# A change to a kernel

A Trainium2 kernel in raw Bass. Each change is traced through the code before it is run; then its result is given, and at the end why.

## The inputs

From the reference program:

~~~python
D_MODEL = 1024
BATCH = 1
SEQ = 256
DEPTH = 2
DEC_BATCH = 8
DEC_SEQ = 1
PAST_LEN = 1024
PAGE_SIZE = 128
N_EVEN = (DEPTH + 1) // 2
N_ODD = DEPTH // 2
MIX_WIDTH = D_MODEL
CONV_CH = MIX_WIDTH // 2
CONV_GROUPS = 8
CONV_W = 3
SGU_CH = MIX_WIDTH // 2
SGU_GROUPS = 4
SGU_GROUP_CH = SGU_CH // SGU_GROUPS
CHUNK = 128
N_HEADS = 16
HEAD_DIM = MIX_WIDTH // N_HEADS
N_KV_HEADS = 4
GROUP = N_HEADS // N_KV_HEADS
ROPE_DIM = HEAD_DIM // 4
ROPE_THETA = 500000.0
IDX_HEADS = 8
IDX_DIM = 64
IDX_ROPE_DIM = IDX_DIM // 4
TOPK_MAX = 256
Q_BLOCK = 64
D_FF = 256 * ((8 * D_MODEL // 3 + 255) // 256)
N_EXPERTS = 8
TOP_K = 2
D_EXPERT = D_MODEL
ALPHA = (2 * DEPTH) ** 0.25
BETA = (8 * DEPTH) ** -0.25
LN_EPS = 1e-5
EVEN_IN = 3 * CONV_CH + 2 * SGU_CH
EVEN_SPLITS = [CONV_CH, 2 * CONV_CH, 3 * CONV_CH, 3 * CONV_CH + SGU_CH]
Q_END = N_HEADS * HEAD_DIM
K_END = Q_END + N_KV_HEADS * HEAD_DIM
V_END = K_END + N_KV_HEADS * HEAD_DIM
QI_END = V_END + IDX_HEADS * IDX_DIM
~~~

The reference program's inputs, by name, type and shape:

~~~text
x_prompt: float32 [1, 256, 1024]
x_sample: float32 [8, 1, 1024]
cache_k: float32 [1, 80, 128, 4, 64]
cache_v: float32 [1, 80, 128, 4, 64]
cache_kidx: float32 [1, 80, 128, 64]
state_conv: float32 [1, 8, 2, 512]
page_table: int32 [8, 8]
ln1_g: float32 [2, 1024]
ln1_b: float32 [2, 1024]
ln2_g: float32 [2, 1024]
ln2_b: float32 [2, 1024]
w_in_even: float32 [1, 1024, 2560]
conv_w: float32 [1, 3, 512]
sgu_ln_g: float32 [1, 512]
sgu_ln_b: float32 [1, 512]
sgu_w: float32 [1, 4, 128, 128]
sgu_b: float32 [1, 4, 128]
w_out_even: float32 [1, 1024, 1024]
ffn_w1: float32 [1, 1024, 2816]
ffn_w3: float32 [1, 1024, 2816]
ffn_w2: float32 [1, 2816, 1024]
w_in_odd: float32 [1, 1024, 2120]
w_out_odd: float32 [1, 1024, 1024]
router_w: float32 [1, 1024, 8]
router_b: float32 [1, 8]
moe_w1: float32 [1, 8, 1024, 1024]
moe_w3: float32 [1, 8, 1024, 1024]
moe_w2: float32 [1, 8, 1024, 1024]
~~~

## The kernel

This version passes the check below. Parts that the changes do not touch are left out, as marked.

~~~python
from contextlib import ExitStack
import numpy as np
import concourse.bass as bass
from concourse import mybir
F32 = mybir.dt.float32
I32 = mybir.dt.int32
U32 = mybir.dt.uint32
ALU = mybir.AluOpType
ACT = mybir.ActivationFunctionType
AX = mybir.AxisListType.X
P = 128
D = 1024
KD = D // P
TP, TS = 256, 8
T = TP + TS
# ... lines 16 to 30 left out
NEG = -1e30
TAKEN = -3e38
NSLOT = 6
NB = 4
V_LN1G, V_LN1B, V_LN2G, V_LN2B, V_SG, V_SB, V_CW, NVEC = 0, 16, 32, 48, 64, 68, 72, 84
QI, KI, KK, VV, QQ = 0, 4, 5, 7, 9
ROPED = [QI, QI + 1, QI + 2, QI + 3, KI, KK, KK + 1] + [QQ + c for c in range(KD)]
class Count:
    def __init__(self, sem):
        self.sem, self.base, self.k, self.phase = sem, 0, 0, 0
    def inc(self, ins, by=1):
# ... lines 42 to 51 left out
def build(nc, x_prompt, x_sample, cache_k, cache_v, cache_kidx, state_conv, page_table,
# ... lines 53 to 57 left out
    with ctx:
        ctx.enter_context(nc.allow_non_contiguous_dma(reason="small tables and packed vectors"))
        def sb(name, shape, dt=F32):
            return ctx.enter_context(nc.sbuf_tensor(name, shape, dt))
        def sem(name):
            return ctx.enter_context(nc.semaphore(name))
# ... lines 64 to 68 left out
        hT = sb("hT", [P, KF, T])
        yT = sb("yT", [P, KD, T])
        scr = sb("scr", [P, 6144])
        cache = sb("cache", [P, 2048])
# ... lines 73 to 90 left out
        ktv = sb("ktv", [P, 2, 512])
        kvs = sb("kvs", [8, 512])
        kit = sb("kit", [P, 3, 64])
        wit = sb("wit", [P, 2, 8])
        stat = sb("stat", [P, 24])
        qiB = sb("qiB", [P, 8, 32])
        digit = sb("digit", [P, 8], I32)
        key = sb("key", [P, 4], I32)
        sst = sb("sst", [P, 8])
        lgr = sb("lgr", [P, 3, 8])
        top = sb("top", [P, 3, 8])
# ... lines 102 to 116 left out
        iotac = sb("iotac", [P, ROUNDS * CAP])
        tokg = sb("tokg", [P, ROUNDS * NE + 1, 2])
        curi = sb("curi", [P, 1], I32)
        curg = sb("curg", [P, 2])
        fin = sb("fin", [P, 3, 16])
        mx8p = sb("mx8p", [P, 8])
        ident = square[:, 0, :]
        rot = square[:, 1, :]
        swap = square[:, 2, :]
        before = square[:, 3, :]
        all1 = square[:, 4, :]
        ps = [ctx.enter_context(nc.psum_tensor(f"ps{i}", [P, 512], F32)) for i in range(8)]
        xtok = scr[:, 0:2048].rearrange("p (t d) -> p t d", t=2)
# ... lines 130 to 145 left out
        S = [scr[:, 2048 + 1024 * i:3072 + 1024 * i].rearrange("p (u h s) -> p u h s", u=2, h=2) for i in range(2)]
        PT = [scr[:, 4096 + 1024 * i:5120 + 1024 * i] for i in range(2)]
        kiraw = scr[:, 0:4096].rearrange("p (b x) -> p b x", b=TS)
        kiT = slot[0][:, :].rearrange("p (b x) -> p b x", b=TS)
        kiw = cache[:, 0:KD * 136].rearrange("p (k n) -> p k n", k=KD)
        X = cache[:, 0:1032]
        qw = cache[:, 1088:1856].rearrange("p (j b w) -> p j b w", j=2, b=TS)
# ... lines 153 to 158 stand in the diff
        eqk = slot[1][:, 2696:3728]
        maskw = yT[:, 0:2, :].rearrange("p c t -> p (c t)")[:, 0:512].rearrange("p (s m) -> p s m", s=4)
        tri = yT[:, 2, 0:256]
        wiT = yT[0:8, 3, :]
        tail = hT[:, 17:22, :].rearrange("p c t -> p (c t)")
        bdiag, dmask, lim, thr0 = tail[:, 0:128], tail[:, 128:136], tail[:, 136:137], tail[:, 137:138]
        hmask = [tail[:, 138 + 256 * i:394 + 256 * i] for i in range(2)]
# ... lines 166 to 186 left out
        group_done = sem("group_done")
        group_free = sem("group_free")
# ... lines 189 to 198 left out
        rot_done, roped, cosd = sem("rot_done"), sem("roped"), sem("cosd")
# ... lines 200 to 206 stand in the diff
        wrow_done, prep_done, qi_ready, wm_done = sem("wrow_done"), sem("prep_done"), sem("qi_ready"), sem("wm_done")
        sdots_done, srel_done, sscore_done, x_copied = sem("sdots_done"), sem("srel_done"), sem("sscore_done"), sem("x_copied")
        ge_done, tally_done, key_read = sem("ge_done"), sem("tally_done"), sem("key_read")
        qw_done = sem("qw_done")
# ... lines 211 to 217 stand in the diff
        xt_t, xt_copied, rows_stored = sem("xt_t"), sem("xt_copied"), sem("rows_stored")
# ... lines 219 to 227 left out
        dchain, tchain = sem("dchain"), sem("tchain")
# ... lines 229 to 236 left out
        G_DOWN = G_UP + 2 * KF
        G_OIN = G_DOWN + KD
# ... lines 239 to 478 left out
        def _(pe):
# ... lines 480 to 618 left out
            for i in range(2):
                for pair in range(2):
# ... lines 621 to 623 left out
                    for j in range(2):
# ... lines 625 to 630 left out
                        if c == 0:
                            pe.wait_ge(ki_in, 16 * TS)
                        if c >= 2:
                            pe.wait_ge(ki_copied, c - 1)
# ... lines 635 to 639 left out
            def rotate(n, g):
# ... lines 641 to 643 left out
                else:
                    pe.wait_ge(group_free, G_OIN + g + 1)
                if q:
                    pe.wait_ge(roped, q)
                pe.matmul(ps[4][:, 0:T], rot, hT[:, n, :], start=True, stop=True).then_inc(rot_done, 1)
                turned.append(n)
            def oin(w, j, m=P, ready=None, mid=None):
# ... lines 651 to 664 stand in the diff
                                       hT[64 * half:64 * half + 64, QI + c0 + c, P * t:P * t + P],
                                       hT[64 * half:64 * half + 64, KI, 0:L], start=True, stop=True)
                    mm.then_inc(dots_done, 1)
# ... lines 668 to 679 left out
            pe.wait_ge(group_free, G_OIN + 6)
# ... lines 681 to 684 left out
            pe.wait_ge(roped, 4)
# ... lines 686 to 734 stand in the diff
                    for t in range(2):
# ... lines 736 to 741 stand in the diff
                if jj == 0:
                    pe.wait_ge(k_in[n % 2][j], 16 * (n // 2 + 1))
                if i >= 2:
                    pe.wait_ge(k_copied, i - 1)
                for r in range(4):
                    mm = pe.transpose(ps[i % 2][:, P * r:P * r + P],
                                      kraw[n % 2][j][:, 256 * r + P * jj:256 * r + P * jj + P], ident)
                mm.then_inc(k_t, 1)
            def k_logits(n, jj):
                hf, par = n // 2, n % 2
                pe.wait_ge(k_copied, 8 * n + 4 * jj + 4)
                for j in range(4):
                    mm = pe.matmul(ps[2 + hf][32 * j:32 * j + 32, :],
                                   qw[:, jj, 2 * j + par, 16 - 16 * par:48 - 16 * par], KT[par][:, j, jj, :],
                                   start=(par == 0 and jj == 0), stop=(par == 1 and jj == 1))
                mm.then_inc(k_mm, 1)
            def logits(u):
# ... lines 759 to 768 stand in the diff
            def probs_t(u, half):
# ... lines 770 to 776 stand in the diff
                    for k in range(nb):
                        mm = pe.transpose(ps[6][:, P * (c * nb + k):P * (c * nb + k) + P],
                                          S[u % 2][:, half, c, P * k:P * k + P], ident)
                mm.then_inc(pt_done, 1)
            def values(u, half):
                t, c0 = u // 4, 2 * (u % 4)
                nb = t + 1
# ... lines 784 to 800 stand in the diff
                    for j in range(4):
                        pe.matmul(ps[2 + par][32 * j:32 * j + 32, 0:256], PTs[:, r, 32 * j:32 * j + 32],
                                  vraw[2 * j + par][:, 256 * r:256 * r + 256], start=(r == 0), stop=False)
# ... lines 804 to 861 stand in the diff
                for par in range(2):
# ... lines 863 to 870 stand in the diff
                out = ps[6][0:m, 8 * t:8 * t + 8]
# ... lines 872 to 950 left out
        def _(act):
# ... lines 952 to 969 left out
            def norm(n, dst, src, g, b, between=None):
# ... lines 971 to 973 left out
                for c in range(n):
                    cen[0] += 1
                    act.wait_ge(centred, cen[0])
                    act.activation(dst[:, c, :], src[:, c, :], ACT.Identity, scale=vec[:, g + c:g + c + 1],
                                   bias=vec[:, b + c:b + c + 1]).then_inc(x_ready, 1)
                    if between:
                        between(c)
            def silus(m):
                if m < 2:
                    act.wait_ge(fold_done, 2 * m + 1)
                    act.activation(silu[:, m, :], silu[:, m, :], ACT.Silu,
                                   bias=fc[:, 4 * m + 1:4 * m + 2]).then_inc(silu_done, 1)
# ... lines 986 to 1007 left out
            def bias_qi(i):
                act.wait_ge(fold_done, 4 + i + 1)
                act.activation(hT[:, QI + i, :], hT[:, QI + i, :], ACT.Identity,
                               bias=fc[:, 2 * i + 1:2 * i + 2]).then_inc(biased, 1)
# ... lines 1012 to 1014 left out
            def evac(i, dst):
                act.wait_ge(group_done, G_OIN + i + 1)
                act.copy(dst, ps[(G_OIN + i) % NB][:, 0:T]).then_inc(group_free, 1)
            def relus(u):
                L = P * (u // 2 + 1)
                for half in range(2):
                    v = 2 * u + half
                    act.wait_ge(dots_done, v + 1)
                    if v >= 2:
                        act.wait_ge(rel_used, v - 1)
                    src = ps[5 + half][:, :].rearrange("p (c s) -> p c s", c=2)[:, :, 0:L]
                    act.activation(rel[half][:, :, 0:L], src, ACT.Relu, scale=0.125).then_inc(rel_done, 1)
            act.wait_ge(group_free, G_OIN + 4)
            evac(4, hT[:, KI, :])
            act.wait_ge(group_done, G_OIN + 6)
            act.mul(wiT, ps[(G_OIN + 5) % NB][0:8, 0:T], 8.0 ** -0.5).then_inc(group_free, 1)
            act.wait_ge(mask_in, 48)
            act.mul(sc[:, 0, 0:P], tri[:, P:2 * P], NEG).then_inc(sc_clear, 1)
            act.mul(sc[:, 1, :], tri, NEG).then_inc(sc_clear, 1)
# ... lines 1034 to 1059 stand in the diff
                    act.copy(kit[0:8, 2, :], ps[6][0:8, 128:192]).then_inc(tok_copied, 1)
            def k_copy(n, jj, j):
                i = 8 * n + 4 * jj + j
                act.wait_ge(k_t, i + 1)
                if n >= 2:
                    act.wait_ge(k_mm, 2 * (n - 2) + jj + 1)
                act.copy(KT[n % 2][:, j, jj, :], ps[i % 2][:, :]).then_inc(k_copied, 1)
            def exps(u, half):
# ... lines 1068 to 1076 stand in the diff
                n = 256 * (u // 4 + 1)
                v = 2 * u + half
                act.wait_ge(pt_done, v + 1)
                if v >= 2:
                    act.wait_ge(o_done, v - 1)
# ... lines 1082 to 1090 stand in the diff
            k_copy(0, 0, 1)
            exps(0, 0)
            exps(0, 1)
            for u in range(4):
# ... lines 1095 to 1100 left out
                probs_by_key(u, 0)
                k_copy(u, 1, 0)
                exps(u + 1, 0)
                probs_by_key(u, 1)
                k_copy(u, 1, 1)
# ... lines 1106 to 1127 stand in the diff
            for t in range(3):
                m = P if t < 2 else 8
                for a in range(2):
                    q = 2 * t + a
                    act.wait_ge(xt_t, q + 1)
                    act.copy(xrow[0:m, t, 512 * a:512 * a + 512], ps[4 + q % 2][0:m, :]).then_inc(xt_copied, 1)
                    if q == 1:
                        act.wait_ge(route_in, 1)
                        act.activation(gate[:, 1, :], gate[:, 0, :], ACT.Exp).then_inc(gate_e, 1)
# ... lines 1137 to 1139 left out
            with act.Fori(0, n) as i:
                for m in range(KD):
                    act.wait_ge(group_done, G_MOE + i * G_EXP + m + 1)
                    act.wait_ge(group_free, G_MOE + i * G_EXP + m - 1)
                    act.activation(silug[:, m % 2, :], ps[(G_MOE + m) % NB][:, 0:CAP], ACT.Silu).then_inc(silu_done, 1)
# ... lines 1145 to 1149 left out
        def _(dve):
            V = nc.vector
            chain = Count(dchain)
            free = Count(group_free)
            norms = [0]
            def mark(ins):
                return chain.inc(ins)
            def link(ins):
                dve.wait_ge(dchain, chain.inc(ins))
# ... lines 1159 to 1199 left out
            def norm(n, src):
# ... lines 1201 to 1209 left out
                at = [mark(V.tensor_tensor(src[:, 0, :], src[:, 0, :], mean[:], ALU.subtract))]
# ... lines 1211 to 1321 left out
            def turn():
                q = ropes[0]
                n = ROPED[q]
                dve.wait_ge(rot_done, q + 1)
                link(V.tensor_tensor(var[:], ps[4][:, 0:T], rope[:, 1, :], ALU.mult))
                dve.wait_ge(cosd, q + 1)
# ... lines 1328 to 1338 stand in the diff
            raw = hT[:, QI:QI + 4, TP:T]
# ... lines 1340 to 1343 left out
            V.tensor_copy(qv[hi, 1, 0], swp[hi]).then_inc(qi_ready, 1)
            dve.wait_ge(mask_in, 48)
# ... lines 1346 to 1353 stand in the diff
                if u == 0:
                    dve.wait_ge(sc_clear, 2)
                for half in range(2):
                    v = 2 * u + half
                    dve.wait_ge(rel_done, v + 1)
                    for c in range(2):
                        wgt = wit[:, t, 2 * (c0 + c) + half:2 * (c0 + c) + half + 1]
                        ins = V.scalar_tensor_tensor(out=sc[:, t, 0:L], in0=rel[half][:, c, 0:L], scalar=wgt,
                                                     in1=sc[:, t, 0:L], op0=ALU.mult, op1=ALU.add)
                        if c == 0:
                            link(ins)
                    ins.then_inc(rel_used, 1)
                    dve.wait_ge(rel_used, v + 1)
            def select(t, rounds):
                L = P * (t + 1)
                dst = work[:, t, 0:L]
                for i in rounds:
                    src = dst if i else sc[:, t, 0:L]
                    link(V.max(out=mx8p[:], in_=src))
                    link(V.match_replace(out=dst, in_to_replace=mx8p[:], in_values=src, imm_value=TAKEN))
                if i == TOPK_P // 8 - 1:
                    link(V.scalar_tensor_tensor(out=dst, in0=dst, scalar=TAKEN / 2, in1=tri[:, 256 - L:256],
                                                op0=ALU.is_gt, op1=ALU.max))
            kx, ki, kt = key[:, 0:1], key[:, 1:2], key[:, 2:3]
            junk = SS
            def radix(s):
                thr = kt.bitcast(F32) if s else thr0
                link(V.tensor_scalar(relB[:, 0:1032], X, thr, 0.0, ALU.is_ge, ALU.add, accum_out=sst[:, 0:1]))
# ... lines 1382 to 1388 stand in the diff
                    link(V.tensor_scalar(kt, ki, 31, 0x7FFFFFFF, ALU.arith_shift_right, ALU.bitwise_and))
                    link(V.scalar_tensor_tensor(out=kx, in0=kt, scalar=-1, in1=ki, op0=ALU.bitwise_xor,
                                                op1=ALU.bitwise_xor))
                else:
                    V.tensor_scalar(ki, b, -1.0, float(1 << (28 - 4 * s)), ALU.add, ALU.mult).then_inc(key_read, 1)
                    dve.wait_ge(key_read, s)
# ... lines 1395 to 1417 stand in the diff
                    at = slice(16 + 8 * j + 4 * half, 20 + 8 * j + 4 * half)
                    ins = V.tensor_copy(qw[rows, j, :, at], q[rows])
            ins.then_inc(qw_done, 1)
            def masked_logits(u):
                t = u // 4
                L = P * (t + 1)
                if u >= 2:
                    dve.wait_ge(pt_done, 2 * (u - 1))
# ... lines 1426 to 1492 stand in the diff
                                    ps[0][:, 32 * j:32 * j + 32].rearrange("p (b g) -> p g b", b=8))
            ins.then_inc(so_done, 1)
# ... lines 1495 to 1501 left out
            dve.wait_ge(dchain, chain.k)
            V.tensor_tensor(gate[:, 0, :], top[:, :, 1], top[:, :, 0], ALU.subtract).then_inc(route_in, 1)
            for t in range(3):
                mark(V.max_index(mxi[:, t, :], top[:, t, :], lgr[:, t, :]))
            dve.wait_ge(dchain, chain.k)
# ... lines 1507 to 1645 left out
    for half in range(2):
# ... lines 1647 to 1658 left out
    for par in range(2):
# ... lines 1660 to 1687 left out
~~~

## The check

Each version is built for the chip and then run in the instruction-level simulator with its race detector on. The run must end, and the outputs must be finite and agree with the reference within bounds. A version can fail by a data race, a semaphore race, a deadlock, NaN or inf, wrong values, a read of memory that it has not written, or a refusal by the build. The simulator fills memory that was never written with NaN and refuses most reads of bytes that still belong to an earlier tile.

## Change 1, to the kernel above

~~~diff
--- before.py
+++ after.py
@@ -153,6 +153,7 @@
         relB = scr[:, 2048:3088]
         wm = scr[:, 3088:3600].rearrange("p (s m) -> p s m", s=4)
         wrow = scr[0:8, 3600:3728]
+        on = [scr[:, 256 * i:256 * i + 256] for i in range(2)]
         SS = slot[1][:, 0:1032]
         PTs = slot[1][:, 1032:2184].rearrange("p (r q) -> p r q", r=9)
         om = [slot[1][:, 2184 + 256 * i:2440 + 256 * i] for i in range(2)]
@@ -200,7 +201,8 @@
         tok_t, tok_copied = sem("tok_t"), sem("tok_copied")
         dots_done, rel_done, rel_used = sem("dots_done"), sem("rel_done"), sem("rel_used")
         sc_clear = sem("sc_clear")
-        lg_done, lg_read, exp_done, prob_done = sem("lg_done"), sem("lg_read"), sem("exp_done"), sem("prob_done")
+        lg_done, lg_read, exp_done = sem("lg_done"), sem("lg_read"), sem("exp_done")
+        on_done, ot_done, own_done, own_read = sem("on_done"), sem("ot_done"), sem("own_done"), sem("own_read")
         pt_done, pt_copied, o_done, o_copied = sem("pt_done"), sem("pt_copied"), sem("o_done"), sem("o_copied")
         idx_done, mask_in, kiw_in = sem("idx_done"), sem("mask_in"), sem("kiw_in")
         ki_in, ki_t, ki_copied = sem("ki_in"), sem("ki_t"), sem("ki_copied")
@@ -211,7 +213,7 @@
         k_in = [[sem(f"k_in{i}{j}") for j in range(4)] for i in range(2)]
         v_in = [sem(f"v_in{i}") for i in range(2)]
         k_t, k_copied, k_mm = sem("k_t"), sem("k_copied"), sem("k_mm")
-        slg_done, smax_done, sexp_done = sem("slg_done"), sem("smax_done"), sem("sexp_done")
+        smax_done, sexp_done = sem("smax_done"), sem("sexp_done")
         spt_done, spt_copied, sv_done, om_done = sem("spt_done"), sem("spt_copied"), sem("sv_done"), sem("om_done")
         so_t, so_done = sem("so_t"), sem("so_done")
         route_in, route_done, gate_e = sem("route_in"), sem("route_done"), sem("gate_e")
@@ -651,14 +653,14 @@
                 group(lambda k: w[:, k, P * j:P * j + m], x, KD, m=m, ready=ready, mid=mid)
             def tally(s):
                 pe.wait_ge(ge_done, s + 1)
-                pe.matmul(ps[7][:, 288 + s:289 + s], bdiag, sst[:, 1:2], start=True, stop=True).then_inc(tally_done, 1)
+                pe.wait_ge(mask_in, 48)
+                out = ps[7 if s < 4 else 3][:, 288 + s:289 + s]
+                pe.matmul(out, bdiag, sst[:, 1:2], start=True, stop=True).then_inc(tally_done, 1)
             def dots(u):
                 t, c0 = u // 2, 2 * (u % 2)
                 L = P * (t + 1)
                 for half in range(2):
-                    if u == 0:
-                        pe.wait_ge(x_copied, 3)
-                    else:
+                    if u:
                         pe.wait_ge(rel_done, 2 * (u - 1) + half + 1)
                     for c in range(2):
                         mm = pe.matmul(ps[5 + half][:, 256 * c:256 * c + L],
@@ -686,49 +688,57 @@
             pe.matmul(ps[7][:, 0:32].rearrange("p (c b) -> p c b", c=4), swap, hT[:, QI:QI + 4, TP:T],
                       start=True, stop=True).then_inc(prep_done, 1)
             oin(wkk, 2, mid=lambda: rotate(KK, 6))
-            pe.wait_ge(qi_ready, 1)
-            pe.wait_ge(wm_done, 1)
-            pe.wait_ge(ki_copied, TS)
             pe.wait_ge(roped, 5)
-            for half in range(2):
-                for j in range(4):
-                    pe.matmul(ps[5 + half][32 * j:32 * j + 32, :], qiB[:, 4 * half + j, :], kiT[:, 4 * half + j, :],
-                              start=True, stop=True)
-            for half in range(2):
-                for j in range(4):
-                    mm = pe.matmul(ps[7][32 * j:32 * j + 32, 256 + 8 * half:264 + 8 * half],
-                                   qiB[0:64, 4 * half + j, :], hT[0:64, KI, TP:T], start=True, stop=True)
-            mm.then_inc(sdots_done, 1)
+            dots(0)
             oin(wkk, 3, mid=lambda: rotate(KK + 1, 7))
-            pe.wait_ge(srel_done, 3)
-            for e in range(2):
+            dots(1)
+            def sample_dots():
+                pe.wait_ge(qi_ready, 1)
+                pe.wait_ge(wm_done, 1)
+                pe.wait_ge(ki_copied, TS)
+                pe.wait_ge(rel_done, 8)
                 for half in range(2):
-                    pe.matmul(ps[5 + e][:, :], wm[:, 2 * half + e, :], relB[:, 512 * half:512 * half + 512],
-                              start=(half == 0), stop=(half == 1))
-            for half in range(2):
-                mm = pe.matmul(ps[7][:, 272:280], wm[:, 2 * half, :], relB[:, 1024 + 8 * half:1032 + 8 * half],
-                               start=(half == 0), stop=(half == 1))
-            mm.then_inc(sscore_done, 1)
-            pe.wait_ge(mask_in, 48)
+                    for j in range(4):
+                        pe.matmul(ps[5 + half][32 * j:32 * j + 32, :], qiB[:, 4 * half + j, :], kiT[:, 4 * half + j, :],
+                                  start=True, stop=True)
+                for half in range(2):
+                    for j in range(4):
+                        mm = pe.matmul(ps[7][32 * j:32 * j + 32, 256 + 8 * half:264 + 8 * half],
+                                       qiB[0:64, 4 * half + j, :], hT[0:64, KI, TP:T], start=True, stop=True)
+                mm.then_inc(sdots_done, 1)
+            def sample_scores():
+                pe.wait_ge(srel_done, 3)
+                for e in range(2):
+                    for half in range(2):
+                        pe.matmul(ps[5 + e][:, :], wm[:, 2 * half + e, :], relB[:, 512 * half:512 * half + 512],
+                                  start=(half == 0), stop=(half == 1))
+                for half in range(2):
+                    mm = pe.matmul(ps[7][:, 272:280], wm[:, 2 * half, :], relB[:, 1024 + 8 * half:1032 + 8 * half],
+                                   start=(half == 0), stop=(half == 1))
+                mm.then_inc(sscore_done, 1)
             for i in range(KD):
                 if i % 4 == 0:
                     arrived(2 + i // 4, 128)
                 oin(wq[i // 4], i % 4)
                 if i:
                     rotate(QQ + i - 1, 10 + i - 1)
-                if i < 4:
-                    dots(i)
-                if i >= 2:
-                    tally(i - 2)
-                if i == 4:
+                if i < 2:
+                    dots(2 + i)
+                if i == 2:
+                    sample_dots()
+                if i == 3:
+                    sample_scores()
+                if i >= 5:
+                    tally(i - 5)
+                if i == 6:
                     pe.wait_ge(roped, 7)
                     pe.wait_ge(group_free, G_OIN + 10)
-                    pe.wait_ge(rel_done, 8)
+                    pe.wait_ge(x_copied, 3)
                     for t in range(2):
                         for c in range(4):
                             mm = pe.transpose(ps[5 + t][:, P * c:P * c + P], hT[:, KK + c, P * t:P * t + P], ident)
                     mm.then_inc(tok_t, 1)
-                if i == 5:
+                if i == 7:
                     pe.wait_ge(tok_copied, 2)
                     for c in range(4):
                         pe.transpose(ps[5][0:8, P * c:P * c + P], hT[:, KK + c, TP:T], ident)
@@ -736,6 +746,7 @@
                         pe.transpose(ps[6][:, 64 * t:64 * t + 64], hT[0:64, KI, P * t:P * t + P], square[0:64, 0, 0:64])
                     pe.transpose(ps[6][0:8, 128:192], hT[0:64, KI, TP:T], square[0:64, 0, 0:64]).then_inc(tok_t, 1)
             rotate(QQ + 7, 17)
+            tally(3)
             assert turned == ROPED, turned
             def k_unit(n, jj, j):
                 i = 8 * n + 4 * jj + j
@@ -759,10 +770,16 @@
                 t, c0 = u // 4, 2 * (u % 4)
                 L = P * (t + 1)
                 for half in range(2):
-                    if u:
-                        pe.wait_ge(lg_read, 2 * (u - 1) + half + 1)
+                    if u in (5, 7):
+                        out = ps[half]
+                        if u == 7:
+                            pe.wait_ge(lg_read, 2 * 5 + half + 1)
+                    else:
+                        out = ps[4 + half]
+                        if u:
+                            pe.wait_ge(lg_read, 2 * (u - 1 if u < 5 else 4) + half + 1)
                     for c in range(2):
-                        mm = pe.matmul(ps[4 + half][:, 256 * c:256 * c + L],
+                        mm = pe.matmul(out[:, 256 * c:256 * c + L],
                                        hT[64 * half:64 * half + 64, QQ + c0 + c, P * t:P * t + P],
                                        hT[64 * half:64 * half + 64, KK + c0 // 4, 0:L], start=True, stop=True)
                     mm.then_inc(lg_done, 1)
@@ -770,7 +787,7 @@
                 t = u // 4
                 nb = t + 1
                 v = 2 * u + half
-                pe.wait_ge(prob_done, v + 1)
+                pe.wait_ge(exp_done, v + 1)
                 if v:
                     pe.wait_ge(pt_copied, v)
                 for c in range(2):
@@ -784,17 +801,23 @@
                 v = 2 * u + half
                 pe.wait_ge(pt_copied, v + 1)
                 if v == 0:
-                    pe.wait_ge(key_read, 7)
+                    pe.wait_ge(key_read, 3)
+                    pe.wait_ge(own_read, 1)
                 if u and half == 0:
                     pe.wait_ge(o_copied, u)
                 head = 2 * (c0 // 4) + half
                 for c in range(2):
                     for k in range(nb):
-                        mm = pe.matmul(ps[7][64 * half:64 * half + 64, P * c:P * c + P],
+                        mm = pe.matmul(ps[7][:, P * c + 64 * half:P * c + 64 * half + 64],
+                                       PT[v % 2][:, P * (c * nb + k):P * (c * nb + k) + P],
                                        ktv[:, k, 256 + 64 * head:320 + 64 * head],
-                                       PT[v % 2][:, P * (c * nb + k):P * (c * nb + k) + P],
                                        start=(k == 0), stop=(k == nb - 1))
                 mm.then_inc(o_done, 1)
+            def heads_t(u):
+                pe.wait_ge(on_done, u + 1)
+                for c in range(2):
+                    mm = pe.transpose(ps[7][:, 256 + P * c:256 + P * c + P], on[u % 2][:, P * c:P * c + P], ident)
+                mm.then_inc(ot_done, 1)
             def sample_values(par):
                 pe.wait_ge(v_in[par], 64)
                 for r in range(RUN):
@@ -804,58 +827,75 @@
                 pe.matmul(ps[2 + par][:, 0:256], PTs[0:8, 8, :], kvs[0:8, 256:512],
                           start=False, stop=True).then_inc(sv_done, 1)
             pe.wait_ge(group_free, G_OOUT)
-            k_unit(0, 0, 0)
-            k_unit(0, 0, 1)
-            tally(6)
             pe.wait_ge(roped, len(ROPED))
             pe.wait_ge(tok_copied, 5)
             logits(0)
+            k_unit(0, 0, 0)
+            k_unit(0, 0, 1)
+            pe.wait_ge(key_read, 3)
             pe.wait_ge(qw_done, 1)
+            for par in range(2):
+                for jj in range(2):
+                    for j in range(4):
+                        mm = pe.matmul(ps[7][32 * j:32 * j + 32, 0:8],
+                                       qw[:, jj, 2 * j + par, 16 - 16 * par:48 - 16 * par], hT[:, KK + jj, TP:T],
+                                       start=(par == 0 and jj == 0), stop=(par == 1 and jj == 1))
+            mm.then_inc(own_done, 1)
             for u in range(4):
                 if u:
                     k_unit(u, 0, 0)
                     k_unit(u, 0, 1)
                     k_logits(u - 1, 1)
                 logits(u + 1)
+                if u:
+                    heads_t(u - 1)
                 if u == 0:
-                    tally(7)
+                    tally(4)
                 k_unit(u, 0, 2)
                 k_unit(u, 0, 3)
                 probs_t(u, 0)
+                if u == 0:
+                    tally(5)
                 k_unit(u, 1, 0)
+                if u == 1:
+                    tally(7)
                 probs_t(u, 1)
                 k_unit(u, 1, 1)
+                if u == 2:
+                    pe.wait_ge(key_read, 7)
+                k_logits(u, 0)
                 values(u, 0)
-                k_logits(u, 0)
                 k_unit(u, 1, 2)
+                if u == 0:
+                    tally(6)
                 k_unit(u, 1, 3)
                 values(u, 1)
             k_logits(3, 1)
             pe.wait_ge(k_copied, 32)
-            for par in range(2):
-                for jj in range(2):
-                    for j in range(4):
-                        mm = pe.matmul(ps[0][32 * j:32 * j + 32, 0:8],
-                                       qw[:, jj, 2 * j + par, 16 - 16 * par:48 - 16 * par], hT[:, KK + jj, TP:T],
-                                       start=(par == 0 and jj == 0), stop=(par == 1 and jj == 1))
-            mm.then_inc(slg_done, 1)
+            logits(5)
             for u in range(4, 8):
-                if u < 7:
-                    logits(u + 1)
                 probs_t(u, 0)
+                heads_t(u - 1)
+                if u < 6:
+                    logits(u + 2)
                 probs_t(u, 1)
-                values(u, 0)
-                values(u, 1)
                 if u == 5:
                     pe.wait_ge(sexp_done, 1)
                     for a in range(2):
                         for r in range(4):
-                            pe.transpose(ps[a][:, P * r:P * r + P], SS[:, 512 * a + P * r:512 * a + P * r + P], ident)
-                    pe.transpose(ps[3][0:8, 0:P], SS[:, 1024:1032], ident).then_inc(spt_done, 1)
+                            mm = pe.transpose(ps[2 + a][:, P * r:P * r + P],
+                                              SS[:, 512 * a + P * r:512 * a + P * r + P], ident)
+                    mm.then_inc(spt_done, 1)
+                if u == 6:
+                    pe.wait_ge(spt_copied, 2)
+                    pe.transpose(ps[2][0:8, 0:P], SS[:, 1024:1032], ident).then_inc(spt_done, 1)
+                if u == 7:
+                    sample_values(1)
+                values(u, 0)
+                values(u, 1)
                 if u == 6:
                     pe.wait_ge(spt_copied, 3)
                     sample_values(0)
-            sample_values(1)
             for par in range(2):
                 pe.wait_ge(om_done, par + 1)
             for j in range(2):
@@ -863,8 +903,9 @@
                     mm = pe.matmul(ps[0][:, 32 * j:32 * j + 32], om[par][:, P * j:P * j + P], pickq,
                                    start=(par == 0), stop=(par == 1))
             mm.then_inc(so_t, 1)
+            heads_t(7)
+            pe.wait_ge(so_done, 1)
             pe.wait_ge(o_copied, 8)
-            pe.wait_ge(so_done, 1)
             proj_with_stats(S_OOUT, y, G_OOUT, by=64)
             for t in range(3):
                 m = P if t < 2 else 8
@@ -1034,26 +1075,31 @@
             evac(6, hT[:, KK, :])
             evac(7, hT[:, KK + 1, :])
             evac(8, hT[:, KK + 2, :])
-            act.wait_ge(sdots_done, 1)
-            for half in range(2):
-                act.activation(relB[:, 512 * half:512 * half + 512], ps[5 + half][:, :], ACT.Relu,
-                               scale=0.125).then_inc(srel_done, 1)
-            act.activation(relB[:, 1024:1040], ps[7][:, 256:272], ACT.Relu, scale=0.125).then_inc(srel_done, 1)
+            relus(0)
             evac(9, hT[:, KK + 3, :])
-            act.wait_ge(sscore_done, 1)
-            for e in range(2):
-                act.copy(X[:, 0:1024].rearrange("q (c e p) -> q e c p", c=4, e=2)[:, e],
-                         ps[5 + e][:, :].rearrange("q (c p) -> q c p", c=4)).then_inc(x_copied, 1)
-            act.copy(X[:, 1024:1032], ps[7][:, 272:280]).then_inc(x_copied, 1)
+            relus(1)
             for i in range(KD):
-                evac(10 + i, hT[:, QQ + i, :])
-                if i < 4:
-                    relus(i)
-                if i == 4:
+                act.wait_ge(group_done, G_OIN + 10 + i + 1)
+                act.mul(hT[:, QQ + i, :], ps[(G_OIN + 10 + i) % NB][:, 0:T], 0.125).then_inc(group_free, 1)
+                if i < 2:
+                    relus(2 + i)
+                if i == 2:
+                    act.wait_ge(sdots_done, 1)
+                    for half in range(2):
+                        act.activation(relB[:, 512 * half:512 * half + 512], ps[5 + half][:, :], ACT.Relu,
+                                       scale=0.125).then_inc(srel_done, 1)
+                    act.activation(relB[:, 1024:1040], ps[7][:, 256:272], ACT.Relu, scale=0.125).then_inc(srel_done, 1)
+                if i == 3:
+                    act.wait_ge(sscore_done, 1)
+                    for e in range(2):
+                        act.copy(X[:, 0:1024].rearrange("q (c e p) -> q e c p", c=4, e=2)[:, e],
+                                 ps[5 + e][:, :].rearrange("q (c p) -> q c p", c=4)).then_inc(x_copied, 1)
+                    act.copy(X[:, 1024:1032], ps[7][:, 272:280]).then_inc(x_copied, 1)
+                if i == 6:
                     act.wait_ge(tok_t, 1)
                     for t in range(2):
                         act.copy(ktv[:, t, :], ps[5 + t][:, :]).then_inc(tok_copied, 1)
-                if i == 5:
+                if i == 7:
                     act.wait_ge(tok_t, 2)
                     act.copy(kvs[:], ps[5][0:8, :]).then_inc(tok_copied, 1)
                     act.copy(kit[:, 0:2, :], ps[6][:, 0:128].rearrange("p (t d) -> p t d", t=2)).then_inc(tok_copied, 1)
@@ -1068,9 +1114,9 @@
                 L = P * (u // 4 + 1)
                 act.wait_ge(lg_read, 2 * u + half + 1)
                 for c in range(2):
-                    col = 4 * (u % 2) + 2 * half + c
+                    col = 4 * (u % 2) + 2 * c + half
                     row_ = S[u % 2][:, half, c, 0:L]
-                    ins = act.activation(row_, row_, ACT.Exp, bias=stat[:, col:col + 1], scale=0.125,
+                    ins = act.activation(row_, row_, ACT.Exp, bias=stat[:, col:col + 1],
                                          accum_out=stat[:, 8 + col:9 + col])
                 ins.then_inc(exp_done, 1)
             def probs_by_key(u, half):
@@ -1082,9 +1128,9 @@
                 act.copy(PT[v % 2][:, 0:n], ps[6][:, 0:n]).then_inc(pt_copied, 1)
             def heads_out(u):
                 t, c0 = u // 4, 2 * (u % 4)
-                act.wait_ge(o_done, 2 * (u + 1))
+                act.wait_ge(ot_done, u + 1)
                 act.copy(yT[:, c0:c0 + 2, P * t:P * t + P],
-                         ps[7][:, 0:256].rearrange("p (c q) -> p c q", c=2)).then_inc(o_copied, 1)
+                         ps[7][:, 256:512].rearrange("p (c q) -> p c q", c=2)).then_inc(o_copied, 1)
             act.wait_ge(even_stored, 16 * 3)
             act.wait_ge(state_stored, 16)
             k_copy(0, 0, 0)
@@ -1106,22 +1152,26 @@
                 exps(u + 1, 1)
                 k_copy(u, 1, 2)
                 k_copy(u, 1, 3)
+            exps(5, 0)
+            exps(5, 1)
             for u in range(4, 8):
+                probs_by_key(u, 0)
                 heads_out(u - 1)
-                if u < 7:
-                    exps(u + 1, 0)
-                    exps(u + 1, 1)
-                probs_by_key(u, 0)
                 probs_by_key(u, 1)
+                if u < 6:
+                    exps(u + 2, 0)
+                    exps(u + 2, 1)
                 if u == 4:
                     act.wait_ge(smax_done, 1)
-                    act.activation(SS, SS, ACT.Exp, bias=sst[:, 2:3], scale=0.125,
-                                   accum_out=sst[:, 3:4]).then_inc(sexp_done, 1)
+                    act.activation(SS, SS, ACT.Exp, bias=sst[:, 2:3], accum_out=sst[:, 3:4]).then_inc(sexp_done, 1)
                 if u == 5:
                     act.wait_ge(spt_done, 1)
                     for a in range(2):
-                        act.copy(PTs[:, 4 * a:4 * a + 4, :].rearrange("p r q -> p (r q)"), ps[a][:, :]).then_inc(spt_copied, 1)
-                    act.copy(PTs[0:8, 8, :], ps[3][0:8, 0:P]).then_inc(spt_copied, 1)
+                        act.copy(PTs[:, 4 * a:4 * a + 4, :].rearrange("p r q -> p (r q)"),
+                                 ps[2 + a][:, :]).then_inc(spt_copied, 1)
+                if u == 6:
+                    act.wait_ge(spt_done, 2)
+                    act.copy(PTs[0:8, 8, :], ps[2][0:8, 0:P]).then_inc(spt_copied, 1)
             heads_out(7)
             squares(KD, rT, (group_free, G_OOUT))
             norm(KD, xT, rT, V_LN1G + 8, V_LN1B + 8)
@@ -1328,11 +1378,13 @@
                 V.tensor_tensor(hT[:, n, :], (mean, rstd)[q % 2][:], var[:], ALU.add).then_inc(roped, 1)
                 ropes[0] += 1
             link(V.memset(qiB[:], 0.0))
+            link(V.memset(cache[:, 1088:1856], 0.0))
+            turn()
             turn()
             dve.wait_ge(group_free, G_OIN + 6)
             V.tensor_copy(wrow.rearrange("h (b q) -> h b q", b=8),
                           wiT[:, TP:T].unsqueeze(2).to_broadcast([8, 8, 16])).then_inc(wrow_done, 1)
-            for q in range(4):
+            for q in range(3):
                 turn()
             dve.wait_ge(prep_done, 1)
             qv = qiB[:, :, 0:16].rearrange("p b (a c e) -> p a e c b", a=2, e=2)
@@ -1346,8 +1398,6 @@
             link(V.tensor_copy(wit[:], ps[7][:, 192:208].rearrange("p (t h) -> p t h", t=2)))
             V.tensor_tensor(wm, ps[7][:, 64:192].unsqueeze(1).to_broadcast([P, 4, P]), maskw,
                             ALU.mult).then_inc(wm_done, 1)
-            turn()
-            turn()
             def weigh(u):
                 t, c0 = u // 2, 2 * (u % 2)
                 L = P * (t + 1)
@@ -1382,7 +1432,7 @@
                 V.tensor_scalar(sst[:, 1:2], sst[:, 0:1], lim, None, ALU.is_ge).then_inc(ge_done, 1)
             def refine(s):
                 dve.wait_ge(tally_done, s + 1)
-                b = ps[7][:, 288 + s:289 + s]
+                b = ps[7 if s < 4 else 3][:, 288 + s:289 + s]
                 if s == 0:
                     link(V.tensor_scalar(ki, b, -1.0, None, ALU.add))
                     link(V.tensor_scalar(ki, ki, 28, None, ALU.logical_shift_left))
@@ -1395,23 +1445,27 @@
                     link(V.tensor_tensor(kx, kx, ki, ALU.bitwise_xor))
                 if s < 7:
                     link(V.tensor_tensor(kt, kx, digit[:, s + 1:s + 2], ALU.bitwise_xor))
-            dve.wait_ge(x_copied, 3)
-            link(V.tensor_tensor(X[:, 1024:1032], X[:, 1024:1032], dmask, ALU.add))
-            radix(0)
-            for i in range(KD):
-                if i >= 2:
-                    refine(i - 2)
-                    radix(i - 1)
+            turn()
+            weigh(0)
+            turn()
+            weigh(1)
+            for i in range(1, KD + 1):
+                if i < 3:
+                    weigh(1 + i)
+                turn()
                 if i < 4:
-                    weigh(i)
-                turn()
-                if 2 <= i < 6:
-                    select(0, range(2 * i - 4, 2 * i - 2))
-                if i >= 4:
-                    select(1, range(2 * i - 8, 2 * i - 6))
-            refine(6)
-            radix(7)
-            link(V.memset(cache[:, 1088:1856], 0.0))
+                    select(0, (range(0, 2), range(2, 4), range(4, 8))[i - 1])
+                if i == 4:
+                    select(1, range(0, 2))
+                    dve.wait_ge(x_copied, 3)
+                    link(V.tensor_tensor(X[:, 1024:1032], X[:, 1024:1032], dmask, ALU.add))
+                    radix(0)
+                if 5 <= i < 8:
+                    refine(i - 5)
+                    radix(i - 4)
+                if 5 <= i < 7:
+                    select(1, range(i - 3, i - 2))
+            dve.wait_ge(roped, len(ROPED))
             for j in range(2):
                 q = hT[:, QQ + 4 * j:QQ + 4 * j + 4, TP:T].rearrange("p x b -> p b x")
                 for half, rows in ((0, lo), (1, hi)):
@@ -1426,67 +1480,82 @@
                 for half in range(2):
                     dve.wait_ge(lg_done, 2 * u + half + 1)
                     dst = S[u % 2][:, half, :, 0:L]
-                    col = 4 * (u % 2) + 2 * half
+                    src = ps[half if u in (5, 7) else 4 + half]
+                    col = 4 * (u % 2) + half
                     link(V.scalar_tensor_tensor(
                         out=dst, in0=work[:, t:t + 1, 0:L].to_broadcast([P, 2, L]), scalar=NEG,
-                        in1=ps[4 + half][:, :].rearrange("p (c s) -> p c s", c=2)[:, :, 0:L],
+                        in1=src[:, :].rearrange("p (c s) -> p c s", c=2)[:, :, 0:L],
                         op0=ALU.mult, op1=ALU.add))
-                    link(V.tensor_reduce(out=stat[:, col:col + 2], in_=dst, axis=AX, op=ALU.max))
-                    V.tensor_scalar(stat[:, col:col + 2], stat[:, col:col + 2], -0.125, None,
-                                    ALU.mult).then_inc(lg_read, 1)
-            def probs(u):
-                L = P * (u // 4 + 1)
-                for half in range(2):
-                    dve.wait_ge(exp_done, 2 * u + half + 1)
-                    col = 4 * (u % 2) + 2 * half
-                    link(V.reciprocal(stat[:, 16 + col:18 + col], stat[:, 8 + col:10 + col]))
-                    for c in range(2):
-                        row_ = S[u % 2][:, half, c, 0:L]
-                        ins = V.tensor_scalar(row_, row_, stat[:, 16 + col + c:17 + col + c], None, ALU.mult)
-                    ins.then_inc(prob_done, 1)
+                    V.tensor_reduce(out=stat[:, col:col + 3:2], in_=dst, axis=AX, op=ALU.max,
+                                    negate=True).then_inc(lg_read, 1)
+            def heads(u):
+                dve.wait_ge(o_done, 2 * (u + 1))
+                col = 4 * (u % 2)
+                link(V.reciprocal(stat[:, 16 + col:20 + col], stat[:, 8 + col:12 + col]))
+                V.tensor_tensor(on[u % 2].rearrange("p (h d) -> p h d", h=4),
+                                ps[7][:, 0:256].rearrange("p (h d) -> p h d", h=4),
+                                stat[:, 16 + col:20 + col].unsqueeze(2).to_broadcast([P, 4, 64]),
+                                ALU.mult).then_inc(on_done, 1)
             kth = kx.bitcast(F32)
+            own = top[:, 0, :]
             masked_logits(0)
-            for u in range(8):
-                if u < 7:
-                    masked_logits(u + 1)
-                probs(u)
+            refine(3)
+            radix(4)
+            dve.wait_ge(own_done, 1)
+            V.tensor_copy(own, ps[7][:, 0:8]).then_inc(own_read, 1)
+            for u in range(4):
+                masked_logits(u + 1)
                 if u == 0:
+                    refine(4)
+                    radix(5)
+                    select(1, range(4, 5))
+                    refine(5)
+                    radix(6)
+                if u == 1:
+                    refine(6)
+                    radix(7)
+                    select(1, range(5, 6))
                     refine(7)
                     mark(V.tensor_scalar(eqk[:, 0:1024].rearrange("q (p r) -> q r p", r=8),
                                          X[:, 0:1024].rearrange("q (r p) -> q r p", r=8), kth, 0.0,
                                          ALU.is_equal, ALU.add, accum_out=sst[:, 4:5]))
                     link(V.tensor_scalar(eqk[:, 1024:1032], X[:, 1024:1032], kth, 0.0,
                                          ALU.is_equal, ALU.add, accum_out=sst[:, 5:6]))
-                if u == 1:
+                if u == 2:
+                    select(1, range(6, 8))
                     link(V.tensor_scalar(X, X, kth, 0.0, ALU.is_lt, ALU.add, accum_out=sst[:, 6:7]))
                     link(V.tensor_tensor(sst[:, 4:5], sst[:, 4:5], sst[:, 5:6], ALU.add))
                     link(V.scalar_tensor_tensor(out=sst[:, 4:5], in0=sst[:, 4:5], scalar=float(TOPK_S - 1032),
                                                 in1=sst[:, 6:7], op0=ALU.add, op1=ALU.add))
                     link(V.tensor_tensor_scan(junk, eqk, eqk, 0.0, ALU.add, ALU.bypass))
-                if u == 2:
+                if u == 3:
                     link(V.scalar_tensor_tensor(out=eqk, in0=junk, scalar=sst[:, 4:5], in1=eqk,
                                                 op0=ALU.is_gt, op1=ALU.mult))
                     mark(V.tensor_tensor(X[:, 0:1024].rearrange("q (r p) -> q r p", r=8),
                                          X[:, 0:1024].rearrange("q (r p) -> q r p", r=8),
                                          eqk[:, 0:1024].rearrange("q (p r) -> q r p", r=8), ALU.add))
                     link(V.tensor_tensor(X[:, 1024:1032], X[:, 1024:1032], eqk[:, 1024:1032], ALU.add))
-                if u == 3:
-                    dve.wait_ge(slg_done, 1)
-                    for a in range(2):
-                        mark(V.scalar_tensor_tensor(out=SS[:, 512 * a:512 * a + 512], in0=X[:, 512 * a:512 * a + 512],
-                                                    scalar=NEG, in1=ps[2 + a][:, :], op0=ALU.mult, op1=ALU.add))
-                    mark(V.scalar_tensor_tensor(out=SS[:, 1024:1032], in0=X[:, 1024:1032], scalar=NEG,
-                                                in1=ps[0][:, 0:8], op0=ALU.mult, op1=ALU.add))
-                    dve.wait_ge(dchain, chain.k)
-                    link(V.reduce_max(sst[:, 7:8], SS, AX))
-                    V.tensor_scalar(sst[:, 2:3], sst[:, 7:8], -0.125, None, ALU.mult).then_inc(smax_done, 1)
+                heads(u)
+            masked_logits(5)
+            dve.wait_ge(k_mm, 8)
+            for a in range(2):
+                mark(V.scalar_tensor_tensor(out=SS[:, 512 * a:512 * a + 512], in0=X[:, 512 * a:512 * a + 512],
+                                            scalar=NEG, in1=ps[2 + a][:, :], op0=ALU.mult, op1=ALU.add))
+            link(V.scalar_tensor_tensor(out=SS[:, 1024:1032], in0=X[:, 1024:1032], scalar=NEG,
+                                        in1=own, op0=ALU.mult, op1=ALU.add))
+            V.tensor_reduce(out=sst[:, 2:3], in_=SS, axis=AX, op=ALU.max, negate=True).then_inc(smax_done, 1)
+            for u in range(4, 8):
+                if u < 6:
+                    masked_logits(u + 2)
                 if u == 5:
                     dve.wait_ge(sexp_done, 1)
                     link(V.reciprocal(sst[:, 3:4], sst[:, 3:4]))
-            for par in range(2):
-                dve.wait_ge(sv_done, par + 1)
-                V.scalar_tensor_tensor(out=om[par], in0=ps[2 + par][:, 0:256], scalar=sst[:, 3:4], in1=hmask[par],
-                                       op0=ALU.mult, op1=ALU.mult).then_inc(om_done, 1)
+                if u == 7:
+                    for par in range(2):
+                        dve.wait_ge(sv_done, par + 1)
+                        V.scalar_tensor_tensor(out=om[par], in0=ps[2 + par][:, 0:256], scalar=sst[:, 3:4],
+                                               in1=hmask[par], op0=ALU.mult, op1=ALU.mult).then_inc(om_done, 1)
+                heads(u)
             dve.wait_ge(so_t, 1)
             for j in range(2):
                 ins = V.tensor_copy(yT[:, 4 * j:4 * j + 4, TP:T],
~~~

### Trace

1. Hunks in order.
 - Names: `on` is placed at `scr[:, 0:512]`. Semaphores `on_done`, `ot_done`, `own_done`, `own_read` come in; `prob_done`, `slg_done` go.
 - PE: `tally` moves to bank 3 for s >= 4. `dots(0)` and `dots(1)` move ahead of the sample index work, and the tallies go later. `logits` uses banks 0/1 for u = 5, 7. `values` produces token-major output in ps[7], and `heads_t` transposes it. The own-key logits go to ps[7][:, 0:8].
 - ACT: q is scaled at evacuation, exp loses its scale, and the tail issues `exps(u + 2)`.
 - DVE: the `cache[:, 1088:1856]` memset moves early. `radix(4..7)` and `refine(3..7)` move in among the masked logits. `heads` replaces `probs`, and the tail issues `masked_logits(u + 2)`.

2. Turn count. `ROPED` has 7 + 8 = 15 entries. The new DVE order gives 2 + 3 before `prep_done`, 2 around `weigh(0)` and `weigh(1)`, then 8: 15. On PE, `dots(0)` follows `roped` 5, and `relus(0)` follows `evac(8)`, whose group is `oin(wkk, 2)`, issued before `dots(0)`. There is no cycle in these lines.

3. Does `dots(0)` lose an ordering when `ki_copied >= TS` and `x_copied >= 3` move away? The index scores now come after the dots, and `sample_dots` has `pe.wait_ge(rel_done, 8)`, so banks 5/6 are read out before the rewrite. The later token transposes wait for `x_copied` 3. The banks of the kidx transposes are in lines left out, so that part stays undecided.

4. Head columns. `masked_logits` writes `stat[:, col:col + 3:2]` with col = 4(u%2) + half, giving half and half + 2. `exps` reads 4(u%2) + 2c + half: the same columns. `values` writes 128c + 64half = 64(2c + half), matching `on`'s `(h d)` and the four reciprocals. The scale 0.125 now sits in Q, so the bias is plain -max. The algebra agrees.

5. Own-key logits in ps[7][:, 0:8]. PE waits for `key_read` 3, raised by `refine(3)` as it reads column 291, and for `qw_done`. DVE raises `own_read` after copying, and `values(0, 0)` waits for it with `pe.wait_ge(own_read, 1)`. The bank is ordered there.

6. Waits at the start of attention, by hand. PE: `logits(0)` raises `lg_done` 1, 2. DVE: `masked_logits(0)` raises `lg_read` 1, 2; `refine(3)` needs `tally_done` 4 from the earlier `tally(3)`; `radix(4)` raises `ge_done` 5. PE then runs the own logits, `logits(1)` and `tally(4)`. `tally(5)` needs `probs_t(0, 0)`, hence `exp_done` 1, which ACT supplies after two k copies. `tally(6)` follows `values(0, 0)`, and `tally(7)` follows `probs_t(1, 0)`. DVE asks for them in this order, so no deadlock shows.

7. What memory does the moved `radix` write? Its unchanged first instruction is `link(V.tensor_scalar(relB[:, 0:1032], X, thr, 0.0, ALU.is_ge, ALU.add, accum_out=sst[:, 0:1]))`. With `relB = scr[:, 2048:3088]`, that is scr columns 2048 to 3079 on every partition. S[0] is `scr[:, 2048:3072]` and S[1] is `scr[:, 3072:4096]`, so the scratch output covers all of S[0] and 8 columns of S[1].

8. Before the change `radix(7)` preceded `masked_logits(0)`, so the alias was dead. Now the DVE order is `masked_logits(0)`, `refine(3)`, `radix(4)`. The first writes S[0][:, half, :, 0:128] and raises `lg_read` to 2. ACT's `exps(0, 0)` waits only for `lg_read` 1, then reads and writes `row_` in S[0], raising `exp_done`.

9. Does anything hold `radix(4)` until those exps and the transposes finish? `refine(3)` waits for `tally_done` 4, and PE issues `tally(3)` before `logits(0)`, so it carries nothing from exp. The `link` waits concern only DVE. Neither `radix` nor the printed part of `refine` waits for `exp_done` or `pt_done`. ACT and DVE are independent engines ordered only by semaphores, as the Trainium skill's overview says. So DVE's write to scr 2048:3080 and ACT's read/write of 2048:2176 and its siblings are unordered: a data race.

10. Could ACT be forced to go first indirectly? The next DVE wait, `own_done`, comes after `radix(4)` and has no exp in its chain. `radix(5)` follows `tally(4)`, again before `probs_t(0, 0)`. So 0/1 comparison results overwrite logits or probabilities of unit 0. If the exps run late, they read those marks instead of logits. `radix(6)` and `radix(7)` also touch S, the latter with unit 2's logits already in S[0].

11. Tail: are the exp sums safe? For u = 4 DVE runs `masked_logits(6)` then `heads(4)`, while ACT runs `exps(6, ...)` after `lg_read` 13 and 14. Both use parity 0: `exps(6)` writes `stat[:, 8:12]`, and `heads(4)` reads the same with `V.reciprocal(stat[:, 16 + col:20 + col], stat[:, 8 + col:12 + col])`. ACT does not wait for `on_done` 5 there; `heads_out(3)` needs only unit 3. This is a second race, met later; u = 5 against `exps(7)` repeats it.

12. The remaining moves. Bank 3 is protected by `if u == 2: pe.wait_ge(key_read, 7)` before `k_logits(2, 0)` starts there. `SS` transposes use banks 2/3 after `sexp_done`, which follows DVE's read of both. `om` for par 1 waits for `sv_done` 2. `work[:, 1]` completes with `select(1, range(6, 8))` at u == 2, ahead of `masked_logits(4)` at u == 3. These hold. Whether scr 0:512 is otherwise live cannot be decided from printed lines.

13. Weighing. The alias of `relB` with S[0] is met first, at `radix(4)` against `exps(0, 0)`, and no printed wait orders it on any schedule. Wrong values would follow too, but the race comes first. The `stat` race comes later. No build refusal or deadlock was found. The expected failure is a data race.

Verdict before the run: it fails with a data race (chance of passing: 3 in 100).

### Result

The version failed with a data race.

~~~text
RaceCondition: Single-core race (core 0)
WRITE(scr) without proper synchronization with prior op WRITE(scr) which is Activation instruction #136, but this WRITE is only synchronized with Activation instructions through #133.
Prior Instruction I-3332 : ACT Activation wait:S[lg_read]>=1 out=[dt.float32@scr_set+2048:[[6144, 128], [1, 128]], dt.float32@stat_set+8:[[24, 128], [1, 1]]] in=[dt.float32@scr_set+2048:[[6144, 128], [1, 128]], dt.float32@stat_set:[[24, 128], [1, 1]], 1, 0] func=ActivationFunctionType.Exp 
Current Instruction I-4284 : DVE TensorScalarPtr wait:S[dchain]>=141 out=[dt.float32@scr_set+2048:[[6144, 128], [1, 1032]], dt.float32@sst_set:[[8, 128], [1, 1]]] in=[dt.float32@cache_set:[[2048, 128], [1, 1032]], dt.float32@key_set+2:[[4, 128], [1, 1]], 0] op0=AluOpType.is_ge reverse0=False op1=AluOpType.add reverse1=False apply_transpose=False is_tensor_scalar_addr=False is_scalar_tensor_tensor=False is_tensor_tensor_scan=False negate_second_output=False  update:S[dchain]++1
~~~

## Trying a fix

Steps 7 to 10 found it: DVE I-4284 is `radix(4)` writing 1032 columns from `scr` 2048, over S[0], which ACT I-3332, `exps(0, 0)`, wrote; DVE is synchronized only through #133, not #136. Later rounds need `SS`, idle until the scan. Step 11's `stat` race needs `on_done`.

~~~diff
--- before.py
+++ after.py
@@ -1114,4 +1114,6 @@
                 L = P * (u // 4 + 1)
                 act.wait_ge(lg_read, 2 * u + half + 1)
+                if u >= 2:
+                    act.wait_ge(on_done, u - 1)
                 for c in range(2):
                     col = 4 * (u % 2) + 2 * c + half
@@ -1429,5 +1431,6 @@
             def radix(s):
                 thr = kt.bitcast(F32) if s else thr0
-                link(V.tensor_scalar(relB[:, 0:1032], X, thr, 0.0, ALU.is_ge, ALU.add, accum_out=sst[:, 0:1]))
+                link(V.tensor_scalar(junk if s >= 4 else relB[:, 0:1032], X, thr, 0.0, ALU.is_ge, ALU.add,
+                                     accum_out=sst[:, 0:1]))
                 V.tensor_scalar(sst[:, 1:2], sst[:, 0:1], lim, None, ALU.is_ge).then_inc(ge_done, 1)
             def refine(s):
~~~

Rounds 4 to 7 no longer touch S, and `lg_done` puts their first write to `slot[1]` after PE's projections. `exps(6)` waits for `heads(4)`, whose `values(4, 1)` needs only ACT work issued earlier, so no wait cycle shows; `exps(7)` is alike. A left-out DMA or store may still use `slot[1]` at `radix(4)`, and `on` may overlap a live buffer in `scr`. Passing is more likely than not. Chance of passing: 77 in 100.

The patched version failed with a data race.

~~~text
RaceCondition: Single-core race (core 0)
READ(yT) without proper synchronization with prior op WRITE(yT) which is Activation instruction #169, but this READ is only synchronized with Activation instructions through #166.
Prior Instruction I-3398 : ACT TensorCopy wait:S[ot_done]>=2 out=[dt.float32@yT_set+528:[[2112, 128], [264, 2], [1, 128]]] in=[dt.float32@ps7_set+256:[[512, 128], [1, 256]]]  update:S[o_copied]++1
[cut]
~~~

### A second try, on top of the first

The first try fell short in reach, not in cause: the `scr` race is gone, and a fault that it hid shows. ACT I-3398 is `heads_out(1)`: waiting for `ot_done` 2, it writes `yT` from 528 = 2 * 264, channels 2 and 3. That covers `tri = yT[:, 2, 0:256]`. The reader is cut from the message; likely it is `select`, whose last round reads `tri`. The change runs that round as `select(1, range(6, 8))` at u == 2, after `heads(1)` has raised `on_done` to 2. That lets `heads_t(1)` raise `ot_done` to 2, so `tri` may already hold head outputs, and DVE has no wait that counts the write. The last round can come before `heads(1)`: rounds 5 to 7 then go at u == 1. A wait for the copy would only read overwritten marks.

~~~diff
--- before.py
+++ after.py
@@ -1518,5 +1518,5 @@
                     refine(6)
                     radix(7)
-                    select(1, range(5, 6))
+                    select(1, range(5, 8))
                     refine(7)
                     mark(V.tensor_scalar(eqk[:, 0:1024].rearrange("q (p r) -> q r p", r=8),
@@ -1526,5 +1526,4 @@
                                          ALU.is_equal, ALU.add, accum_out=sst[:, 5:6]))
                 if u == 2:
-                    select(1, range(6, 8))
                     link(V.tensor_scalar(X, X, kth, 0.0, ALU.is_lt, ALU.add, accum_out=sst[:, 6:7]))
                     link(V.tensor_tensor(sst[:, 4:5], sst[:, 4:5], sst[:, 5:6], ALU.add))
~~~

The `tri` read now precedes `heads(1)` on DVE, and `on_done` 2, `heads_t(1)` and `ot_done` 2 carry that order to the ACT write. `select` waits for no other engine, so moving it adds no cycle, and `work[:, 1]` is still complete before `masked_logits(4)`. `maskw` and `wiT` were read out earlier. What remains is a fault later in attention, such as an alias in left-out lines; the printed tail waits trace clean. Chance of passing: 80 in 100.

The patched version passed the check.

The run confirms that both reported races are gone; the patched version was not run on a chip. It cures both. The copy in `heads_out(1)` does not cover all of `tri`: it writes columns 0 to 127 of channel 2, the first half, while the last round of `select(1, ...)` reads all 256 columns. That `tri` is read in round 7 rests on `TOPK_P`, which is not printed. The message does not show the reader either, but the second patch moved only rounds 6 and 7, and the race went. The `on_done` wait, not proven alone, gives up the overlap of `exps(6, ...)` with `heads(4)` and of `exps(7, ...)` with `heads(5)`; by the code, taking the reciprocals before `masked_logits(u + 2)`, behind a wait for `exp_done` 2 * (u + 1), would also do (not run). Rounds 6 and 7 lose their place at u == 2.

## Why change 1 failed

The deciding rule comes from the Trainium skill's overview page: engines run in parallel, ordered only by semaphores, and unsynced access to the same memory is a real hazard. Before the change `radix(7)` and the last `select` both stood before `masked_logits(0)` on DVE, so no exp and no head output had been released. A chip could lose logits or probabilities of unit 0 too (not run). For `tri` the rule is that a buffer's last read must be ordered before the write that reuses its bytes, here by a chain of waits.

The trace in hindsight. Steps 7 to 9 decided it: the column overlap, then the missing `exp_done` or `pt_done`. The first result settles step 9: nothing indirect orders the pair.

Step 11's second fault follows from the code; no run reported it, and the patched version orders `exps(6, ...)` after `heads(4)` by `on_done`.

Step 12 was wrong to let `select(1, range(6, 8))` at u == 2 hold: it followed `work[:, 1]` and left `tri` unchecked. The run of the first try met that race. Step 1 counts `refine(7)` among the steps that move in among the masked logits, but it stood there before, at u == 0. Step 3's kidx banks and step 12's scr 0:512 rested on left-out lines; the passing run showed no fault there.

To carry over. When a step is moved later into another phase, list its throwaway outputs and its inputs as well as its results, expand each alias to columns, and look for a wait that covers the other engine's use of those bytes.
